# A change to a kernel

A Trainium2 kernel in raw Bass. Each change is traced through the code before it is run; then its result is given, and at the end why.

## The inputs

From the reference program:

~~~python
D_MODEL = 1024
BATCH = 1
SEQ = 1024
DEPTH = 2
N_EVEN = (DEPTH + 1) // 2
N_ODD = DEPTH // 2
NORM_EPS = 1e-5
GLA_HEADS = 4
GLA_DK = 64
GLA_DV = 128
GLA_KEY = GLA_HEADS * GLA_DK
GLA_VAL = GLA_HEADS * GLA_DV
GLA_GATE_RANK = 16
GLA_GATE_NORMALIZER = 16.0
GLA_CHUNK = 64
RWKV_HEADS = 8
RWKV_HEAD = 64
RWKV_W = RWKV_HEADS * RWKV_HEAD
RWKV_DECAY_RANK = 64
RWKV_A_RANK = 64
RWKV_LN_EPS = 64e-5
RWKV_SHIFT = 3 * RWKV_W + RWKV_DECAY_RANK + RWKV_A_RANK
MIX0 = GLA_VAL + RWKV_W
SPLIT0 = [GLA_KEY, 2 * GLA_KEY, 2 * GLA_KEY + GLA_VAL,
          2 * GLA_KEY + GLA_VAL + GLA_GATE_RANK,
          2 * GLA_KEY + GLA_VAL + GLA_GATE_RANK + RWKV_SHIFT]
IN0 = 2 * GLA_KEY + GLA_VAL + GLA_GATE_RANK + RWKV_SHIFT + MIX0
SPLIT_RWKV = [RWKV_W, 2 * RWKV_W, 3 * RWKV_W, 3 * RWKV_W + RWKV_DECAY_RANK]
SWA_Q_HEADS = 16
SWA_KV_HEADS = 4
SWA_GROUP = SWA_Q_HEADS // SWA_KV_HEADS
SWA_HEAD = 64
WINDOW = 128
ROPE_DIMS = SWA_HEAD // 4
ROPE_THETA = 500000.0
def setup_inputs(seed: int = 0) -> dict:
    key = jax.random.key(seed)
    ks = jax.random.split(key, 24)
    f32 = jnp.float32
    nrm = lambda k, s: jax.random.normal(k, s, f32)
    return {
        "x": nrm(ks[0], (BATCH, SEQ, D_MODEL)),
        "norm_w": 1.0 + 0.02 * nrm(ks[1], (DEPTH, D_MODEL)),
        "w_in0": nrm(ks[2], (N_EVEN, D_MODEL, IN0)) * D_MODEL ** -0.5,
        "gla_gk_up": nrm(ks[3], (N_EVEN, GLA_GATE_RANK, GLA_KEY)) * GLA_GATE_RANK ** -0.5,
        "gla_gk_bias": 0.1 * nrm(ks[4], (N_EVEN, GLA_KEY)),
        "gla_norm_w": 1.0 + 0.02 * nrm(ks[5], (N_EVEN, GLA_DV)),
        "rwkv_mu": jax.random.uniform(ks[6], (N_EVEN, RWKV_SHIFT), f32),
        "rwkv_w0": jax.random.uniform(ks[7], (N_EVEN, RWKV_W), f32, -4.0, 1.0),
        "rwkv_w_up": nrm(ks[8], (N_EVEN, RWKV_DECAY_RANK, RWKV_W)) * 0.5 * RWKV_DECAY_RANK ** -0.5,
        "rwkv_a0": 0.2 * nrm(ks[9], (N_EVEN, RWKV_W)),
        "rwkv_a_up": nrm(ks[10], (N_EVEN, RWKV_A_RANK, RWKV_W)) * 0.5 * RWKV_A_RANK ** -0.5,
        "rwkv_k_k": 0.85 + 0.05 * nrm(ks[11], (N_EVEN, RWKV_W)),
        "rwkv_k_a": 1.0 + 0.05 * nrm(ks[12], (N_EVEN, RWKV_W)),
        "rwkv_r_k": 0.1 * nrm(ks[13], (N_EVEN, RWKV_HEADS, RWKV_HEAD)),
        "rwkv_ln_w": 1.0 + 0.02 * nrm(ks[14], (N_EVEN, RWKV_W)),
        "rwkv_ln_b": 0.02 * nrm(ks[15], (N_EVEN, RWKV_W)),
        "w_out0": nrm(ks[16], (N_EVEN, MIX0, D_MODEL)) * MIX0 ** -0.5,
        "w_in1": nrm(ks[17], (N_ODD, D_MODEL, IN1)) * D_MODEL ** -0.5,
        "b_in1": 0.02 * nrm(ks[18], (N_ODD, SWA_QKV)),
        "attn_sinks": 0.5 * nrm(ks[19], (N_ODD, SWA_Q_HEADS)),
        "w_out1": nrm(ks[20], (N_ODD, MIX1, D_MODEL)) * MIX1 ** -0.5,
        "b_out1": 0.02 * nrm(ks[21], (N_ODD, D_MODEL)),
        "final_norm_w": 1.0 + 0.02 * nrm(ks[22], (D_MODEL,)),
    }
def setup_inputs(seed=0):
    import zlib
    import numpy as np
    out = dict(_drawn_inputs(seed))
    spreads = {}
    factors = {'gla_gk_bias': 3.512,
     'gla_norm_w': 101.02,
     'rwkv_w_up': 3.812,
     'rwkv_k_k': 71.96,
     'rwkv_k_a': 2.891,
     'rwkv_ln_w': 128.466,
     'rwkv_ln_b': 118.995,
     'b_in1': 106.64,
     'attn_sinks': 200.0,
     'b_out1': 47.891,
     'final_norm_w': 22.606,
     'rwkv_r_k': 8.0,
     'w_in1': 4.582,
     'w_out1': 4.341}
    for name, (base, spread) in spreads.items():
        noise = np.random.default_rng([zlib.crc32(name.encode()), seed]).standard_normal(out[name].shape)
        drawn = base * np.exp(spread * noise) if base else spread * noise
        out[name] = __import__('jax').numpy.asarray(drawn.astype(out[name].dtype))
    for name, factor in factors.items():
        out[name] = (out[name] * factor).astype(out[name].dtype)
    return out
~~~

## The kernel

This version passes the check below. Parts that the changes do not touch are left out, as marked.

~~~python
import math
from contextlib import ExitStack
import concourse.bass as bass
from concourse import mybir
F = mybir.dt.float32
FR = mybir.dt.float32r
I32 = mybir.dt.int32
ALU = mybir.AluOpType
ACT = mybir.ActivationFunctionType
AX = mybir.AxisListType
ds = bass.ds
P = 128
T = 1024
# ... lines 14 to 16 left out
C = 64
NC = T // C
HB = 512
PAIRS = 4
GP = 2
LEVELS = 6
# ... lines 23 to 44 left out
def trunk(nc, x, w0t, wup, gkup, wout0, w1t, wv1, bv1, wout1, par, bout1, fnorm, ident_d, istack_d, bdones_d,
          maska_d, scan_d, maskd_d, maskb_d, cos_d, sin_d, band_d, out):
    root = ExitStack()
    with root:
        def sb(name, shape, dt=F, ctx=root):
            return ctx.enter_context(nc.sbuf_tensor(name, shape, dt))
# ... lines 51 to 53 left out
        banks = root.enter_context(nc.psum_tensor("ps", [P, 8, HB], F))
        PS = [banks[:, i, :] for i in range(8)]
# ... lines 56 to 67 left out
        rows = {n: sem("rows_" + n) for n in ("done", "added", "normed")}
# ... lines 69 to 71 left out
        def norm_transpose(rows, normed, scratch, high, low, norm_name, load=None, extra_load=None,
# ... lines 73 to 79 left out
            scaled, turned, kept_act, kept_dve, eps_set = norm_sems.values()
# ... lines 81 to 83 left out
            with nc.Block() as block:
                @block.sync
                def _(sp):
                    if rows is not None:
                        for t in range(TT):
                            sp.dma_start(rows[:, t, :], load[:, t, :]).then_inc(row_in[t], 16)
# ... lines 90 to 96 left out
                def _(act):
                    act.wait_ge(eps_set, again + 1)
                    for t in range(TT if rows is not None else 0):
# ... lines 100 to 102 left out
                        act.activation(scratch, rows[:, t, :], ACT.Square, accum_out=ms[:, t:t + 1]).then_inc(squared, 1)
# ... lines 104 to 106 left out
                    for g in range(2 * TT):
                        half, k = divmod(g, KT)
                        act.wait_ge(turned, g0 + g + 1)
# ... lines 110 to 112 left out
                def _(dve):
                    dve.memset(eps, EPS).then_inc(eps_set, 1)
                    for t in range(TT if rows is not None else 0):
# ... lines 116 to 118 left out
                        dve.tensor_scalar(rows[:, t, :], rows[:, t, :], rs[:, t:t + 1], None, ALU.mult).then_inc(scaled, 1)
# ... lines 120 to 129 left out
                def _(pe):
                    pe.wait_ge(const_in, 16 * 3)
                    for g in range(16):
# ... lines 133 to 140 left out
                        last.then_inc(turned, 1)
        VQ = sb("VQ", [P, KT, T])
        GV = sb("GV", [P, 4, T])
        AR = sb("AR", [P, 2, PAIRS, T])
# ... lines 145 to 151 left out
        with layer0:
            BK = sb("BK", [P, 2, PAIRS, T], ctx=layer0)
# ... lines 154 to 197 left out
            with loop:
                chunks0(nc, sb, sem, loop, banks, AR, VT, VQ, GV, G, GG, small, ident, istack, bdones, maska_d, maskd_d,
# ... lines 200 to 246 left out
def project0(nc, sem, PS, HNH, HNL, WA, WBK, WRAW, WH, WL, parts, wup_sb, xw, gk_sb, gkup, spills,
# ... lines 248 to 282 left out
    with nc.Block() as block:
# ... lines 284 to 371 left out
        def _(act):
            def keep(n, dst, func, **kw):
                act.wait_ge(tile_done, n + 1)
                for h in range(2):
                    ins = act.activation(dst[:, h * HB:(h + 1) * HB], tile_bank[n % 2][h][:], func, **kw)
                ins.then_inc(tile_kept, 1)
# ... lines 378 to 385 left out
            for p in range(PAIRS):
# ... lines 387 to 390 left out
                for j, bias in enumerate(("w0", "a0")):
                    act.wait_ge(low_done, 2 * p + j + 1)
                    for h in range(2):
                        ins = act.activation((sw, sa)[j][:, h * HB:(h + 1) * HB], PS[4 + 2 * j + h][:], ACT.Sigmoid,
                                             bias=col(bias, p))
                    ins.then_inc(low_kept, 1)
# ... lines 397 to 407 left out
                for h in range(2):
                    ins = act.activation(nrm[:, h * HB:(h + 1) * HB], PS[4 + h][:], ACT.Sqrt)
                ins.then_inc(kk_nrm, 1)
# ... lines 411 to 414 left out
            for h in range(2):
                ins = act.activation(mixd[0:16, h * HB:(h + 1) * HB], tile_bank[W0_GLOW % 2][h][0:16, :], ACT.Copy)
            ins.then_inc(glow_kept, 1)
            act.wait_ge(glow_kept, 1)
            act.activation(small[:, 57:58], small[:, 57:58], ACT.Copy).then_inc(tile_kept, 1)
            for j in range(GP):
                z = (nrm, cum)[j]
                act.wait_ge(gz_done, j + 1)
                for h in range(2):
                    ins = act.activation(z[:, h * HB:(h + 1) * HB], PS[4 + 2 * j + h][:], ACT.Identity, bias=col("gk_bias", j))
                ins.then_inc(gz_kept, 1)
# ... lines 426 to 447 left out
        def _(dve):
            count = [0]
            def link(ins):
                count[0] += 1
                ins.then_inc(chain, 1)
                dve.wait_ge(chain, count[0])
            def mix(n, mu, dst, t=mixd):
# ... lines 455 to 457 left out
                dve.scalar_tensor_tensor(out=dst, in0=t, scalar=mu, in1=raw[:, 1:T + 1],
                                         op0=ALU.mult, op1=ALU.add).then_inc(mixed, 1)
# ... lines 460 to 476 left out
            for p in range(PAIRS):
# ... lines 478 to 498 left out
                dve.tensor_tensor(BK[:, 0, p, :], kk, e2, ALU.mult).then_inc(pair_done, 1)
# ... lines 500 to 517 left out
def chunks0(nc, sb, sem, ctx, banks, AR, VT, VQ, GV, G, GG, small, ident, istack, bdones, maska_d, maskd_d, maskb_d,
            SG, col, spills, spilled, w_dram, w_in, x_dram, row_in, row_turn, h1_dram, h1_out, wv1, wv_in, w1t, w1_in,
            W1, WV, rms, rows, H1):
    def buf(name, shape, dt=F):
        return sb(name, shape, dt, ctx=ctx)
    ND = T // P
    HEADS = 2 * PAIRS
    JOIN = LEVELS - 2
    B = C // 2
    QTR = [(e, b, slice(e * C + b * B, e * C + (b + 1) * B)) for e in range(2) for b in range(2)]
    def half(i):
# ... lines 529 to 534 stand in the diff
        return buf(f"shared{kept[0]}", [P, *shape])
    maska = buf("maska", [P, 2, C])
    near = buf("near", [P, LEVELS, B], I32)
    first = buf("first", [P, C], I32)
    BK = [buf(f"BKS{i}", [P, 2, PAIRS, P]) for i in range(2)]
    QK = [buf(f"QKS{i}", [P, 2, GP, P]) for i in range(2)]
    GVS = buf("GVS", [P, 2 * GP, P])
    WO = [VQ[:, PAIRS:2 * PAIRS, :], buf("WO1", [P, PAIRS, T])[:, :, :]]
    RB, OT = (buf(n, [P, PAIRS, P]) for n in ("RB", "OT"))
    BA, AK = ([GV[:, 2 * m + i, :].rearrange("p (a q k t) -> p a q k t", a=2, q=PAIRS, k=2) for i in range(2)]
              for m in range(2))
    TM = [shared(HEADS, B) for _ in range(JOIN + 1)]
    X, T21 = shared(HEADS, B), shared(HEADS, B)
# ... lines 548 to 560 stand in the diff
    GA = [buf(f"GA{i}", [P, 2, GP, C]) for i in range(2)]
    GS = [buf(f"GS{i}", [P, GP, P]) for i in range(3)]
    GKP, GKT = buf("GKP", [P, GP, P]), buf("GKT", [P, GP, P])
    GVT, GO = (buf(n, [P, 2 * GP, P]) for n in ("GVT", "GO"))
    osum, ovar, gss = small[:, 0:8], small[:, 8:16], small[:, 16:20]
    leps, geps = small[:, 20:21], small[:, 21:22]
    ms, mb, rs, eps = small[:, 32:40], small[:, 40:48], small[:, 48:56], small[:, 24:25]
    bank = [banks[:, i, :] for i in range(8)]
# ... lines 569 to 575 stand in the diff
             "g_squared g_reduced g_rooted g_inverted g_scaled affine biased gated out_done out_added row_half")
    s = {n: sem("c_" + n) for n in names.split()}
    s.update(rms)
    s.update(rows)
    def after(eng, name, n):
        if n > 0:
            eng.wait_ge(s[name], n)
    turn_no = {}
    for p in range(ND + 2):
        for name, d, there in (("v", p, p < ND), ("s", p, p < ND), ("k", p, p < ND),
                               ("o", p - 2, 0 <= p - 2), ("b", p, p < ND),
                               ("gv", p, p < ND), ("go", p - 1, 0 <= p - 1 < ND), ("gk", p, p < ND)):
            if there:
                turn_no[name, d] = len(turn_no) + 1
    def tokens(d, e=None, b=None):
        at = d * P + (0 if e is None else e * C) + (0 if b is None else b * B)
        return slice(at, at + (P if e is None else C if b is None else B))
    with nc.Block() as block:
        @block.sync
        def _(sp):
            sp.dma_start(maska[:], maska_d).then_inc(s["masks_in"], 16)
            sp.dma_start(maskd, maskd_d).then_inc(s["masks_in"], 16)
            sp.dma_start(maskb, maskb_d[:, 0]).then_inc(s["masks_in"], 16)
            def load_keys(d):
                sp.dma_start(BK[d % 2][:], spills[0][d]).then_inc(s[f"bk_in{d % 2}"], 16)
# ... lines 601 to 613 left out
            for p in range(ND + 3):
                if 2 <= p + 1 < ND:
                    sp.wait_ge(s["k_prod"], p)
# ... lines 617 to 619 left out
                    sp.wait_ge(s["qs_prod"], p)
# ... lines 621 to 628 left out
                if p + 1 < ND:
                    sp.wait_ge(s["turned"], turn_no["gv", p])
# ... lines 631 to 641 left out
        def _(pool):
            def scale_keys(dst, src, g, d, turn, done):
                if d:
                    pool.wait_ge(s["turned"], turn_no[turn, d - 1])
                pool.wait_ge(s[f"{'qk' if turn == 'gk' else 'bk'}_in{d % 2}"], 16 * (d // 2 + 1))
                n = dst.shape[1]
                pool.tensor_tensor(dst[:].rearrange("p q (e t) -> p q e t", e=2),
                                   src.rearrange("p q (e t) -> p q e t", e=2),
                                   g[:, :, 2 * d:2 * d + 2].unsqueeze(3).to_broadcast([P, n, 2, C]), ALU.mult
                                   ).then_inc(s[done], 1)
# ... lines 652 to 659 left out
            def scale_output(d):
                after(pool, "o_inverted", d + 1)
                if d:
                    pool.wait_ge(s["turned"], turn_no["o", d - 1])
# ... lines 664 to 670 left out
            def bonus(d):
                after(pool, "gated", d - 2)
                if d:
                    pool.wait_ge(s["turned"], turn_no["s", d - 1])
                pool.wait_ge(s[f"bk_in{d % 2}"], 16 * (d // 2 + 1))
                pool.tensor_tensor(OT[:], AR[:, 1, :, tokens(d)], BK[d % 2][:, 1], ALU.mult).then_inc(s["rk"], 1)
            def gate_output(d):
                after(pool, "affine", d + 1)
                pool.wait_ge(s["turn_kept"], turn_no["s", d])
                pool.tensor_tensor(OT[:], OT[:], VT[:, :, tokens(d)], ALU.add).then_inc(s["biased"], 1)
# ... lines 681 to 685 left out
            for b in GA:
                ins = pool.memset(b[:], 0.0)
            ins.then_inc(s["zeroed"], 1)
# ... lines 689 to 711 left out
        def _(pe):
            turns = [0]
            def heads():
                return ((a, q, a * PAIRS + q) for q in range(PAIRS) for a in range(2))
            def turn(count, src):
                after(pe, "turn_kept", turns[0])
                turns[0] += 1
# ... lines 719 to 730 stand in the diff
                after(pe, "ba_kept", d + 1)
                after(pe, "x0_kept", d + 1)
                pe.wait_ge(s[f"qk_in{d % 2}"], 16 * (d // 2 + 1))
# ... lines 734 to 739 stand in the diff
                    for e in range(2):
                        for a in range(2):
                            last = pe.matmul(bank[a][half(e), P + j * C:P + (j + 1) * C], QK[d % 2][half(a), 1, j, half(e)],
                                             QK[d % 2][half(a), 0, j, half(e)], start=True, stop=True)
                last.then_inc(s["a_prod"], 1)
            def join(d, l):
# ... lines 746 to 750 left out
                for a, q, h in heads():
                    for e, b, rows in QTR:
                        last = pe.matmul(bank[4][rows, h * B:(h + 1) * B], BA[d % 2][rows, a, q, 0, b * B:(b + 1) * B],
# ... lines 754 to 781 left out
            def extend_halves(d):
                after(pe, "t21_kept", d + 1)
                after(pe, "xt_kept", JOIN * (d + 1))
                for a, q, h in heads():
                    for e in range(2):
                        upper, lower = QTR[2 * e][2], QTR[2 * e + 1][2]
                        last = pe.matmul(bank[6][upper, h * C + B:(h + 1) * C], T21[lower, h, :],
                                         XT[d % 2][lower, h, B:C], start=True, stop=True)
                last.then_inc(s["x12_prod"], 1)
            def read_state(d, e):
                c = 2 * d + e
                after(pe, "s_kept", c)
                if e == 0:
# ... lines 795 to 809 stand in the diff
                for a, q, h in heads():
                    pe.matmul(bank[3][half(a), q * C:(q + 1) * C], KS[d % 2][half(e), q, a, :], VS[d % 2][half(e), q, a, :],
                              start=(q == 0), stop=False, skip_group_check=True)
            def add_solved(d, e):
# ... lines 814 to 820 stand in the diff
                after(pe, "ak_kept", min(d + 2, ND))
                for q in range(PAIRS):
                    for e in range(2):
                        for a in range(2):
                            last = pe.matmul(bank[a][half(e), q * C:(q + 1) * C], AR[half(a), 1, q, tokens(d, e)],
# ... lines 826 to 847 stand in the diff
                after(pe, "turn_kept", turn_no["gk", d])
                for j in range(GP):
                    for e in range(2):
                        for a in range(2):
                            last = pe.matmul(bank[e][half(a), j * P:(j + 1) * P], GKT[half(e), j, half(a)],
                                             GVT[half(e), 2 * j + a, :], start=True, stop=True)
                last.then_inc(s["gls_prod"], 1)
            def gla_state_output(d):
                after(pe, "gs_kept", 2 * d + 2)
                for j in range(GP):
                    for e in range(2):
                        for a in range(2):
                            last = pe.matmul(bank[a][half(e), j * P:(j + 1) * P], QK[d % 2][half(a), 0, j, half(e)],
                                             GS[(2 * d + e) % 3][half(a), j, :], start=(j == 0), stop=False,
                                             skip_group_check=True)
                last.then_inc(s["qs_prod"], 1)
            def gla_near_output(d):
# ... lines 865 to 870 left out
                last.then_inc(s["go_prod"], 1)
            def bonus_sums(d):
# ... lines 873 to 876 left out
                for q in range(PAIRS):
                    last = pe.matmul(bank[7][:, q * P:(q + 1) * P], RB[:, q, :], OT[:, q, :], start=True, stop=True)
                last.then_inc(s["turned"], 1)
            def output_products(d, h, ks):
                if not 0 <= d < ND:
                    return
                for k in ks:
                    if k == 0:
                        pe.wait_ge(s["gated"], d + 1)
                        pe.wait_ge(s["turn_kept"], turn_no["go", d])
                        after(pe, "out_added", 2 * d + h)
                        if d == 0 and h == 0:
                            for loaded in w_in:
                                pe.wait_ge(loaded, 16)
                    last = pe.matmul(bank[5][:], SG[:, k, tokens(d)], WO[k // PAIRS][:, k % PAIRS, h * HB:(h + 1) * HB],
# ... lines 892 to 898 stand in the diff
                ahead, back = n < ND, 0 <= o < ND
                normed = 0 <= o - 1 < ND
                if back:
                    read_state(o, 0)
                output_products(o - 2, 1, (0,))
                if ahead:
                    join(n, 1)
                output_products(o - 2, 1, (1,))
                if back:
                    gla_state(o)
                if ahead:
# ... lines 910 to 939 left out
                if back:
                    read_state(o, 1)
                if ahead:
                    extend(n, 3)
                if back:
                    add_keys(o, 1)
                    solve(o, 1)
                if ahead:
# ... lines 948 to 954 stand in the diff
                if ahead:
                    after(pe, "b_scaled", n + 1)
                    turn(PAIRS, lambda q: BP[:, q, :])
                    extend(n, 4)
                output_products(o - 1, 0, (0,))
                if back:
                    after(pe, "go_kept", o + 1)
                    state_output(o)
                if ahead:
                    pe.wait_ge(s["gv_in"], 16 * (n + 1))
                    turn(2 * GP, lambda q: GVS[:, q, :])
                output_products(o - 1, 0, (1,))
                if back:
# ... lines 968 to 979 stand in the diff
                if back:
                    after(pe, "g_scaled", o + 1)
                    turn(2 * GP, lambda q: GO[:, q, :])
                if n + 1 < ND:
                    near_and_gla(n + 1)
                output_products(o - 1, 0, (6, 7))
                if ahead:
# ... lines 987 to 989 left out
        def _(dve):
            def keep_cross(dst, d, prod, done):
                after(dve, prod, d + 1)
                dve.tensor_tensor(dst[d % 2].rearrange("p a q k t -> p a q (k t)"),
                                  PAIR.rearrange("p a (q k) -> p a q k", q=PAIRS),
                                  maska[:].rearrange("p k t -> p (k t)").unsqueeze(1).unsqueeze(1)
                                  .to_broadcast([P, 2, PAIRS, P]), ALU.mult).then_inc(s[done], 1)
# ... lines 997 to 1001 left out
            def keep_products(d):
                after(dve, "a_prod", d + 1)
                dve.copy_predicated(TM[0][:].rearrange("p (a q) t -> p a q t", a=2),
                                    near[:, 0].unsqueeze(1).unsqueeze(1).to_broadcast([P, 2, PAIRS, B]),
                                    PAIR[:, :, 0:P].rearrange("p a (q t) -> p a q t", q=PAIRS))
                dve.copy_predicated(GA[d % 2][:], maska[:, 1].unsqueeze(1).unsqueeze(1).to_broadcast([P, 2, GP, C]).bitcast(I32),
                                    PAIR[:, :, P:2 * P].rearrange("p a (j t) -> p a j t", j=GP)).then_inc(s["ga_kept"], 1)
            def keep_join(d, l):
                after(dve, "t_prod", (JOIN + 1) * d + l)
                dve.copy_predicated(TM[l][:], near[:, l].unsqueeze(1).to_broadcast([P, HEADS, B]),
                                    bank[4][:, 0:HEADS * B].rearrange("p (h t) -> p h t", h=HEADS)).then_inc(s["tm_kept"], 1)
            def right_side(d, e):
# ... lines 1014 to 1021 stand in the diff
                after(dve, "s_decayed", c + 1)
                dve.tensor_tensor(S[(c + 1) % 4][:].rearrange("p q v -> p (q v)"), SD[:].rearrange("p q v -> p (q v)"),
                                  bank[3][:, 0:PAIRS * C], ALU.add).then_inc(s["s_kept"], 1)
            def new_gla_state(d):
                after(dve, "gls_prod", d + 1)
                for e in range(2):
# ... lines 1028 to 1030 left out
                    for j in range(GP):
                        ins = dve.scalar_tensor_tensor(out=GS[(c + 1) % 3][:, j, :], in0=GS[c % 3][:, j, :],
                                                       scalar=GG[:, j, c:c + 1], in1=bank[e][:, j * P:(j + 1) * P],
                                                       op0=ALU.mult, op1=ALU.add)
                    ins.then_inc(s["gs_kept"], 1)
            def centre(d):
# ... lines 1037 to 1042 left out
                dve.scalar_tensor_tensor(out=OC[:].rearrange("p (a q) v -> p a q v", a=2),
                                         in0=osum.rearrange("p (a q) -> p a q", a=2).unsqueeze(3).to_broadcast([P, 2, PAIRS, C]),
                                         scalar=-1.0 / C, in1=o.rearrange("p a (q v) -> p a q v", q=PAIRS),
                                         op0=ALU.mult, op1=ALU.add).then_inc(s["o_centred"], 1)
            def variance(d):
                after(dve, "o_squared", d + 1)
                dve.tensor_reduce(ovar, OQ[:], AX.X, ALU.add).then_inc(s["o_reduced"], 1)
# ... lines 1050 to 1052 left out
            def gla_norm_of(d):
                after(dve, "g_squared", d + 1)
                dve.tensor_reduce(gss, GQ, AX.X, ALU.add).then_inc(s["g_reduced"], 1)
# ... lines 1056 to 1061 left out
            def gate_gla(d):
                dve.wait_ge(s["turned"], turn_no["go", d])
                sg = SG[:, 0:4, tokens(d)]
                dve.scalar_tensor_tensor(out=sg, in0=bank[7][:].rearrange("p (h t) -> p h t", h=2 * GP), scalar=col("gla_norm"),
                                         in1=sg, op0=ALU.mult, op1=ALU.mult).then_inc(s["turn_kept"], 1)
            def keep_bonus(d):
                dve.wait_ge(s["turned"], turn_no["s", d])
                dve.wait_ge(s["turned"], turn_no["v", d])
                v = VT[:, :, tokens(d)]
                dve.tensor_tensor(v, v, bank[7][:].rearrange("p (q t) -> p q t", q=PAIRS), ALU.mult
                                  ).then_inc(s["turn_kept"], 1)
# ... lines 1073 to 1087 left out
            dve.memset(bank[6][:], 0.0).then_inc(s["spare_zero"], 1)
# ... lines 1089 to 1093 left out
            dve.tensor_tensor(eye, istack[:, 0:B], istack[:, B:C], ALU.add).then_inc(s["masks_set"], 1)
# ... lines 1095 to 1100 left out
            for p in range(ND + 3):
                n, o = p, p - 1
                ahead, back = n < ND, 0 <= o < ND
# ... lines 1104 to 1135 left out
                if n + 1 < ND:
                    keep_cross(BA, n + 1, "b_prod", "ba_kept")
                    keep_first_turned(n + 1)
                if back:
# ... lines 1140 to 1143 left out
        @block.scalar
        def _(act):
            def keep(dst, src, done):
                act.activation(dst, src, ACT.Copy).then_inc(s[done], 1)
            def keep_turn(dst, name, d):
# ... lines 1149 to 1154 stand in the diff
                after(act, "xt_prod", JOIN * d + l)
                keep(flat(XT[d % 2]), bank[6][:], "xt_kept")
            def keep_t21(d):
                after(act, "t_prod", (JOIN + 1) * (d + 1))
                keep(flat(T21), bank[4][:, 0:HEADS * B], "t21_kept")
            def keep_x12(d):
                after(act, "x12_prod", d + 1)
# ... lines 1162 to 1171 stand in the diff
            def root_gla(d):
                after(act, "g_reduced", d + 1)
                act.activation(gss, gss, ACT.Sqrt, scale=1.0 / P, bias=geps).then_inc(s["g_rooted"], 1)
            def root_output(d):
                after(act, "o_reduced", d + 1)
                act.activation(ovar, ovar, ACT.Sqrt, scale=1.0 / C, bias=leps).then_inc(s["o_rooted"], 1)
            def affine(d):
                act.wait_ge(s["turned"], turn_no["o", d])
                after(act, "gated", d)
                act.wait_ge(s["turned"], turn_no["s", min(d + 2, ND - 1)])
                for q in range(PAIRS):
                    ins = act.activation(OT[:, q, :], bank[7][:, q * P:(q + 1) * P], ACT.Identity,
                                         scale=col("ln_w", q), bias=col("ln_b", q))
                ins.then_inc(s["turn_kept"], 1)
                act.wait_ge(s["turn_kept"], turn_no["o", d])
                act.activation(small[:, 57:58], small[:, 57:58], ACT.Copy).then_inc(s["affine"], 1)
# ... lines 1188 to 1210 left out
            act.activation(XT0[:], istack[:].unsqueeze(1).to_broadcast([P, HEADS, C]), ACT.Copy).then_inc(s["presets"], 1)
            for p in range(ND + 3):
                n, o = p, p - 1
                ahead, back = n < ND, 0 <= o < ND
# ... lines 1215 to 1219 left out
                if back:
                    keep_solved(o, 0)
                if ahead:
                    keep_turn(VS[n % 2][:].rearrange("p q a v -> p (q a v)"), "v", n)
                    keep_x(n, 2)
                    keep_turn(KS[n % 2][:].rearrange("p q a v -> p (q a v)"), "k", n)
                if back:
                    keep_gla(o)
                if normed:
                    affine(o - 1)
                if ahead:
                    keep_x(n, 3)
                if back:
# ... lines 1233 to 1239 stand in the diff
                if ahead:
                    keep_turn(GVT[:].rearrange("p h v -> p (h v)"), "gv", n)
                    keep_t21(n)
                    keep_key_values(n)
                    keep_x12(n)
                    keep_turn(GKT[:].rearrange("p j v -> p (j v)"), "gk", n)
# ... lines 1246 to 1258 left out
def out_project(nc, sem, PS, A, AH, AL, WH, WL, R, tables, tables_dram, small, scratch, out, split, rms, r, rows,
# ... lines 1260 to 1266 left out
    with nc.Block() as block:
# ... lines 1268 to 1276 left out
        def _(pe):
            pe.wait_ge(split, 2 * KT)
            for t in range(TT):
# ... lines 1280 to 1286 left out
                last.then_inc(s["done"], 1)
        @block.gpsimd
        def _(pool):
            pool.wait_ge(s["tables_in"], 32)
            for t in range(TT):
                pool.wait_ge(row_in[t], 16 * turn)
                pool.tensor_tensor(R[:, t, :], R[:, t, :], BO, ALU.add).then_inc(s["biased"], 1)
        @block.scalar
        def _(act):
            def high(t):
                if t >= 2:
                    act.wait_ge(s["done"], t - 1)
                act.activation(AH[:, t % 2], A[:, :, t * P:(t + 1) * P], ACT.Copy).then_inc(s["high"], 1)
# ... lines 1300 to 1309 left out
        def _(dve):
# ... lines 1311 to 1322 left out
            for t in range(TT):
                dve.wait_ge(s["biased"], t + 1)
                dve.wait_ge(s["done"], t + 1)
                for h in range(2):
                    cols = slice(h * HB, (h + 1) * HB)
                    ins = dve.tensor_tensor(R[:, t, cols], R[:, t, cols], PS[2 * (t % 4) + h][:], ALU.add)
                ins.then_inc(s["added"], 1)
# ... lines 1330 to 1334 left out
def project_values(nc, sem, PS, HNH, HNL, WVH, WVL, BV, KTT, V1, band, band_d, band_in, rope_in, extra_pool):
    v_done, v_kept = sem("p1_v_done"), sem("p1_v_kept")
    with nc.Block() as block:
# ... lines 1338 to 1344 left out
        def _(pe):
            for t in range(TT):
                if t >= 2:
                    pe.wait_ge(v_kept, t - 1)
                tokens = slice(t * P, (t + 1) * P)
                products3(pe, PS[4 + t % 2][:, 0:256], lambda k: (HNH[:, k, tokens], WVH[:, k, :]),
                          lambda k: (HNL[:, k, tokens], WVL[:, k, :]), KT).then_inc(v_done, 1)
        @block.vector
        def _(dve):
# ... lines 1354 to 1356 left out
            for t in range(TT):
                dve.wait_ge(v_done, t + 1)
                dve.tensor_tensor(V1[:, t + 1, :], PS[4 + t % 2][:, 0:256], BV[:], ALU.add).then_inc(v_kept, 1)
def project1(nc, sem, PS, HNH, HNL, W1, WH, WL, COS, SIN, SW, QT, KTT, SG1, small, w1t, col, w_in, w_turns, parts,
# ... lines 1361 to 1367 left out
    with nc.Block() as block:
# ... lines 1369 to 1405 left out
        def _(act):
            def keep(n, dst, func, **kw):
                act.wait_ge(tile_done, n + 1)
                for h in range(2):
                    ins = act.activation(dst[:, h * HB:(h + 1) * HB], PS[2 * (n % 2) + h][:], func, **kw)
                ins.then_inc(tile_kept, 1)
# ... lines 1412 to 1419 left out
        def _(dve):
            count = [0]
            def link(ins):
                count[0] += 1
                ins.then_inc(chain, 1)
# ... lines 1425 to 1441 left out
def attend(nc, sb, sem, ctx, staged, QH, QL, KH, KL, PS, QT, KTT, V1, SG1, band, band_in, small, col, ident, free,
# ... lines 1443 to 1445 left out
    SC, PR, PT = (b.rearrange("p (u a k) -> p u a k", u=2, a=2) for b in free[0:3])
# ... lines 1447 to 1455 left out
    with nc.Block() as block:
        def after(eng, name, n, plain=False):
            if not isinstance(n, int) or n > 0:
                eng.wait_ge(s[name], n)
                if plain:
                    eng.sem_inc(s["step"], 1)
# ... lines 1462 to 1499 left out
        def _(pe):
            def scores(g, j, u):
                after(pe, "scored", g - 1)
                for a in range(2):
                    rows = slice(a * C, (a + 1) * C)
# ... lines 1505 to 1508 left out
            def turn_probs(t, j):
# ... lines 1510 to 1515 left out
                last.then_inc(s["turned"], 1)
# ... lines 1517 to 1549 left out
        def _(act):
            def body(n, u, turn, steps):
                for j in steps:
# ... lines 1553 to 1557 left out
                    for a in range(2):
                        h = 2 * j + a
                        ins = act.activation(PR[:, j % 2, a, :], SC[:, j % 2, a, :], ACT.Exp, scale=-1.0, bias=nm[:, h:h + 1],
                                             accum_out=rs[:, h:h + 1])
                    ins.then_inc(s["exped"], 1)
# ... lines 1563 to 1568 left out
        def _(dve):
            def heads(b):
                return slice(2 * HT * b, 2 * HT * (b + 1))
            def mask_and_max(g, j, first):
                after(dve, "s_prod", g + 1, plain=True)
                after(dve, "exped", g - 1, plain=True)
                for a in range(2):
                    h = 2 * j + a
                    ins = dve.tensor_tensor_reduce(SC[:, j % 2, a, :], PS[2 * (j % 2) + a][:, 0:2 * P],
                                                   band[:, 0 if first else 1, :], -1.0, nsink[:, h:h + 1],
                                                   ALU.add, ALU.min, nm[:, h:h + 1])
                ins.then_inc(s["scored"], 1)
# ... lines 1581 to 1588 left out
            def denominators(half, b):
                after(dve, "es_exp", half + 1)
                dve.tensor_tensor(es[:, heads(b)], es[:, heads(b)], rs[:, heads(b)], ALU.add).then_inc(s["es_added"], 1)
                dve.wait_ge(s["es_added"], half + 1)
                dve.reciprocal(es[:, heads(b)], es[:, heads(b)]).then_inc(s["es_ready"], 1)
# ... lines 1594 to 1624 left out
def _layout(inputs):
# ... lines 1626 to 1644 left out
    heads = [order[i * C] // C for i in range(16)]
# ... lines 1646 to 1668 left out
    one = np.arange(P)
# ... lines 1670 to 1676 left out
    maskd = np.zeros((P, LEVELS, C), np.int32)
# ... lines 1678 to 1686 left out
    half = 8
# ... lines 1688 to 1717 left out
~~~

## The check

Each version is built for the chip and then run in the instruction-level simulator with its race detector on. The run must end, and the outputs must be finite and agree with the reference within bounds. A version can fail by a data race, a semaphore race, a deadlock, NaN or inf, wrong values, a read of memory that it has not written, or a refusal by the build. The simulator fills memory that was never written with NaN and refuses most reads of bytes that still belong to an earlier tile.

## Change 1, to the kernel above

~~~diff
--- before.py
+++ after.py
@@ -529,6 +529,8 @@
         return slice(i * C, (i + 1) * C)
     def flat(b):
         return b[:].rearrange("p h t -> p (h t)")
+    def swapped(e, a):
+        return half(e ^ a)
     kept = [0]
     def shared(*shape):
         kept[0] += 1
@@ -548,13 +550,13 @@
     XT0 = shared(HEADS, C)
     XT = [buf(f"XTL{i}", [P, HEADS, C]) for i in range(2)]
     VS, KS, BT = ([buf(f"{n}{i}", [P, PAIRS, 2, C]) for i in range(2)] for n in ("VS", "KS", "BT"))
-    AKV, RR, U = (buf(n, [P, HEADS, C]) for n in ("AKV", "RR", "U"))
+    AKV, RR, U = (buf(n, [P, 2, PAIRS, C]) for n in ("AKV", "RR", "U"))
     S = [buf(f"S{i}", [P, PAIRS, C]) for i in range(4)]
     SD = buf("SD", [P, PAIRS, C])
     KP, BP = shared(PAIRS, P), shared(PAIRS, P)
     OC, SQ = buf("OC", [P, HEADS, C]), buf("CSQ", [P, HEADS, C])
     OQ, GQ = SQ, SQ[:].rearrange("p h v -> p (h v)").rearrange("p (h v) -> p h v", v=P)
-    maskd = RR[:].rearrange("p h v -> p (h v)")[:, 0:LEVELS * C].rearrange("p (l t) -> p l t", t=C).bitcast(I32)
+    maskd = RR[:].rearrange("p e q v -> p (e q v)")[:, 0:LEVELS * C].rearrange("p (l t) -> p l t", t=C).bitcast(I32)
     maskb = OC[:].rearrange("p h v -> p (h v)")[:, 0:2 * C].rearrange("p (h t) -> p h t", h=2).bitcast(I32)
     OB = buf("OB", [P, PAIRS, 2, C])
     eye = OB[:, 0, 0, 0:B]
@@ -569,7 +571,7 @@
     PAIR, STATE = banks[:, 0:2, :], banks[:, 2:4, :]
     names = ("bk_in0 bk_in1 qk_in0 qk_in1 gv_in masks_in masks_set zeroed presets spare_zero "
              "b_prod a_prod k_prod t_prod x_prod xt_prod x12_prod as_prod u_prod m_prod akv_prod rs_prod o_prod "
-             "gls_prod qs_prod go_prod turned "
+             "ko_prod akv0_prod gls_prod qs_prod go_prod turned "
              "ba_kept x0_kept ga_kept ak_kept tm_kept x_kept xt_kept t21_kept x12_kept rr_kept u_kept s_kept akv_kept "
              "turn_kept gs_kept go_kept k_scaled b_scaled gk_scaled s_decayed rk "
              "o_summed o_centred o_squared o_reduced o_rooted o_inverted o_scaled "
@@ -719,12 +721,12 @@
                 for q in range(count):
                     last = pe.transpose(bank[7][:, q * P:(q + 1) * P], src(q), ident[:])
                 last.then_inc(s["turned"], 1)
-            def cross(d, left, done):
+            def cross(d, left, done, side):
                 pe.wait_ge(s[f"bk_in{d % 2}"], 16 * (d // 2 + 1))
                 for q in range(PAIRS):
                     for e in range(2):
                         for a in range(2):
-                            last = pe.matmul(bank[a][half(e), q * P:(q + 1) * P], left[half(a), q, half(e)],
+                            last = pe.matmul(bank[a][side(e, a), q * P:(q + 1) * P], left[half(a), q, half(e)],
                                              AR[half(a), :, q, tokens(d, e)], start=True, stop=True)
                 last.then_inc(s[done], 1)
             def near_and_gla(d):
@@ -734,6 +736,7 @@
                 for q in range(PAIRS):
                     for e, b, rows in QTR:
                         for a in range(2):
+                            rows = slice((e ^ a) * C + b * B, (e ^ a) * C + (b + 1) * B)
                             pe.matmul(bank[a][rows, q * B:(q + 1) * B], AR[half(a), 0, q, tokens(d, e, b)],
                                       BK[d % 2][half(a), 0, q, e * C + b * B:e * C + (b + 1) * B], start=True, stop=True)
                 for j in range(GP):
@@ -795,15 +798,16 @@
                     after(pe, "akv_kept", d + 1)
                 for q in range(PAIRS):
                     for a in range(2):
-                        last = pe.matmul(bank[2 + a][half(e), q * C:(q + 1) * C], AR[half(a), 0, q, tokens(d, e)],
+                        last = pe.matmul(bank[2][swapped(e, a), q * C:(q + 1) * C], AR[half(a), 0, q, tokens(d, e)],
                                          S[c % 4][half(a), q, :], start=True, stop=True)
                 last.then_inc(s["as_prod"], 1)
             def solve(d, e):
                 c = 2 * d + e
                 after(pe, "x12_kept", d + 1)
                 for a, q, h in heads():
-                    last = pe.matmul(bank[2][half(e), h * C:(h + 1) * C], XT[d % 2][half(e), h, :], RR[half(e), h, :],
-                                     start=True, stop=True)
+                    side = swapped(e, a)
+                    last = pe.matmul(bank[2][side, (PAIRS + q) * C:(PAIRS + q + 1) * C], XT[d % 2][side, h, :],
+                                     RR[side, e, q, :], start=True, stop=True)
                 last.then_inc(s["u_prod"], 1)
             def add_keys(d, e):
                 after(pe, "rr_kept", 2 * d + e + 1)
@@ -814,7 +818,8 @@
                 c = 2 * d + e
                 after(pe, "u_kept", c + 1)
                 for a, q, h in heads():
-                    last = pe.matmul(bank[3][half(a), q * C:(q + 1) * C], BT[d % 2][half(e), q, a, :], U[half(e), h, :],
+                    side = swapped(e, a)
+                    last = pe.matmul(bank[3][half(a), q * C:(q + 1) * C], BT[d % 2][side, q, a, :], U[side, e, q, :],
                                      start=False, stop=True, skip_group_check=True)
                 last.then_inc(s["m_prod"], 1)
             def state_output(d):
@@ -826,22 +831,40 @@
                                              S[(2 * d + e) % 4][half(a), q, :], start=(q == 0), stop=False,
                                              skip_group_check=True)
                 last.then_inc(s["rs_prod"], 1)
+            def key_output(d, a, q):
+                for e in range(2):
+                    last = pe.matmul(bank[a][half(e), q * C:(q + 1) * C], AK[d % 2][half(e), a, q, 1, :],
+                                     VS[d % 2][half(e), q, a, :], start=False, stop=False, skip_group_check=True)
+                return last
+            def solved_output(d, a, q):
+                for e in range(2):
+                    side = swapped(e, a)
+                    last = pe.matmul(bank[a][half(e), q * C:(q + 1) * C], BA[d % 2][side, a, q, 1, :], U[side, e, q, :],
+                                     start=False, stop=True, skip_group_check=True)
+                return last
             def near_output(d):
                 after(pe, "rs_prod", d + 1)
-                for a, q, h in heads():
-                    for left, right in ((AK[d % 2][:, a, q, 1, :], VS[d % 2][:, q, a, :]),
-                                        (BA[d % 2][:, a, q, 1, :], U[:, h, :])):
-                        for e in range(2):
-                            last = pe.matmul(bank[a][half(e), q * C:(q + 1) * C], left[half(e)], right[half(e)],
-                                             start=False, stop=True, skip_group_check=True)
+                for q in range(PAIRS):
+                    last = key_output(d, 1, q)
+                last.then_inc(s["ko_prod"], 1)
+            def rest_of_output(d):
+                after(pe, "ko_prod", d + 1)
+                for q in range(PAIRS):
+                    key_output(d, 0, q)
+                    solved_output(d, 1, q)
+                for q in range(PAIRS):
+                    last = solved_output(d, 0, q)
                 last.then_inc(s["o_prod"], 1)
-            def key_values(d):
-                after(pe, "ak_kept", d + 1)
-                for a, q, h in heads():
+            def key_values(d, a):
+                if a:
+                    after(pe, "akv0_prod", d + 1)
+                else:
+                    after(pe, "ak_kept", d + 1)
+                for q in range(PAIRS):
                     for e in range(2):
-                        last = pe.matmul(bank[2][half(e), h * C:(h + 1) * C], AK[d % 2][half(e), a, q, 0, :],
-                                         VS[d % 2][half(e), q, a, :], start=True, stop=True)
-                last.then_inc(s["akv_prod"], 1)
+                        last = pe.matmul(bank[2][swapped(e, a), (e * PAIRS + q) * C:(e * PAIRS + q + 1) * C],
+                                         AK[d % 2][half(e), a, q, 0, :], VS[d % 2][half(e), q, a, :], start=True, stop=True)
+                last.then_inc(s["akv_prod" if a else "akv0_prod"], 1)
             def gla_state(d):
                 after(pe, "ga_kept", min(d + 2, ND))
                 after(pe, "o_centred", d)
@@ -892,7 +915,7 @@
                                      start=(k == 0), stop=(k == KT - 1))
                     if k == KT - 1:
                         last.then_inc(s["out_done"], 1)
-            cross(0, BK[0][:, 0], "b_prod")
+            cross(0, BK[0][:, 0], "b_prod", swapped)
             near_and_gla(0)
             for p in range(ND + 3):
                 n, o = p, p - 1
@@ -948,7 +971,7 @@
                     after(pe, "go_kept", n)
                     if n == 0:
                         after(pe, "ga_kept", 1)
-                    cross(n, BK[n % 2][:, 1], "k_prod")
+                    cross(n, BK[n % 2][:, 1], "k_prod", lambda e, a: half(e))
                     join(n, 4)
                 if back:
                     add_solved(o, 1)
@@ -968,12 +991,16 @@
                     near_output(o)
                 if ahead:
                     join_halves(n)
-                    key_values(n)
+                    key_values(n, 0)
+                if back:
+                    rest_of_output(o)
+                if ahead:
+                    key_values(n, 1)
                 output_products(o - 1, 0, (2, 3))
                 if n + 1 < ND:
                     after(pe, "ak_kept", n + 1)
                     after(pe, "o_centred", o + 1)
-                    cross(n + 1, BK[(n + 1) % 2][:, 0], "b_prod")
+                    cross(n + 1, BK[(n + 1) % 2][:, 0], "b_prod", swapped)
                 if ahead:
                     extend_halves(n)
                 output_products(o - 1, 0, (4, 5))
@@ -1014,8 +1041,8 @@
                 c = 2 * d + e
                 after(dve, "as_prod", c + 1)
                 after(dve, "akv_kept", d + 1)
-                dve.tensor_tensor(RR[half(e)].rearrange("p (a q) v -> p a (q v)", a=2), STATE[half(e), :, 0:PAIRS * C],
-                                  AKV[half(e)].rearrange("p (a q) v -> p a (q v)", a=2), ALU.add).then_inc(s["rr_kept"], 1)
+                dve.tensor_tensor(RR[:, e].rearrange("p q v -> p (q v)"), bank[2][:, 0:PAIRS * C],
+                                  AKV[:, e].rearrange("p q v -> p (q v)"), ALU.add).then_inc(s["rr_kept"], 1)
             def new_state(d, e):
                 c = 2 * d + e
                 after(dve, "m_prod", c + 1)
@@ -1149,6 +1176,13 @@
                 act.wait_ge(s["turned"], turn_no[name, d])
                 n = GP if name == "gk" else PAIRS
                 keep(dst, bank[7][:, 0:n * P], "turn_kept")
+            def keep_decayed(d):
+                act.wait_ge(s["turned"], turn_no["b", d])
+                b = bank[7].rearrange("p (q a v) -> p q a v", q=PAIRS, a=2)
+                act.activation(BT[d % 2][:, :, 0, :], b[:, :, 0, :], ACT.Copy)
+                for e in range(2):
+                    ins = act.activation(BT[d % 2][half(1 - e), :, 1, :], b[half(e), :, 1, :], ACT.Copy)
+                ins.then_inc(s["turn_kept"], 1)
             def keep_x(d, l):
                 after(act, "x_prod", JOIN * d + l)
                 keep(flat(X), bank[4][:, HEADS * B:2 * HEADS * B], "x_kept")
@@ -1162,10 +1196,10 @@
                 keep(XT[d % 2][:, :, B:C], bank[6][:].rearrange("p (h t) -> p h t", h=HEADS)[:, :, B:C], "x12_kept")
             def keep_solved(d, e):
                 after(act, "u_prod", 2 * d + e + 1)
-                keep(U[half(e)].rearrange("p h v -> p (h v)"), bank[2][half(e), :], "u_kept")
+                keep(U[:, e].rearrange("p q v -> p (q v)"), bank[2][:, PAIRS * C:2 * PAIRS * C], "u_kept")
             def keep_key_values(d):
                 after(act, "akv_prod", d + 1)
-                keep(flat(AKV), bank[2][:], "akv_kept")
+                keep(AKV[:].rearrange("p e q v -> p (e q v)"), bank[2][:], "akv_kept")
             def keep_gla(d):
                 after(act, "go_prod", d + 1)
                 keep(GO[:].rearrange("p (j a) v -> p a j v", a=2), PAIR[:, :, 0:GP * P].rearrange("p a (j v) -> p a j v", j=GP), "go_kept")
@@ -1233,7 +1267,7 @@
                     keep_solved(o, 1)
                 square_row(o - 2)
                 if ahead:
-                    keep_turn(BT[n % 2][:].rearrange("p q a v -> p (q a v)"), "b", n)
+                    keep_decayed(n)
                     keep_x(n, 4)
                 if back:
                     root_gla(o)
~~~

### Trace

1. Hunks in order.
 - `swapped(e, a)` returns `half(e ^ a)`.
 - `AKV, RR, U` become `[P, 2, PAIRS, C]`; `maskd` re-views `RR`.
 - Semaphores `ko_prod` and `akv0_prod` are added.
 - `cross` takes `side`; `near_and_gla` overrides `rows`.
 - `read_state` moves to bank 2, columns 0:256; `solve` moves to bank 2, columns 256:512.
 - `add_solved` reads `BT[side]` and `U[side, e]`.
 - `near_output` is split into a=1 keys and `rest_of_output`.
 - `key_values` is split by `a`.
 - The main loop reorders these calls.
 - `right_side`, `keep_solved`, `keep_key_values` and a new `keep_decayed` follow the layout.

2. Shapes. Old `[P, 8, 64]` and new `[P, 2, 4, 64]` are both 2048 bytes per partition, so space is unchanged. `maskd` takes 6*64 = 384 of 512 elements, as an int32 view. The names string has its spaces. Two more semaphores are taken. The complete total is not printed, but growth is two.

3. Layout of BA. `cross(…, swapped)` writes `bank[a][half(e^a)]`: for a=0, chunk e sits in half e; for a=1, in half 1-e. `near_and_gla` gives a=1, e=0, b=1 rows 96:128, the same half. `keep_cross` and `keep_products` keep partitions in place. Could a mask differ between halves? The masks were applied to chunk 0 in the lower and chunk 1 in the upper half, with chunk-local indices, and `to_broadcast` runs over a and q only. The mask construction is left out; the old use required the same local triangle in both halves. `join` pairs `BA[rows]` with `bank[4][rows]`, and `extend_halves` pairs `upper` with `lower` for both e, so each half is self-contained. The hidden part of the inverse is not printed. XT for a=1 therefore lies in the swapped half, as `solve` expects.

4. Right side, e=0: a=0 goes to half 0 and a=1 to half 1, columns q*64. e=1: a=0 goes to half 1 and a=1 to half 0. All 128 partitions × 256 columns are written, and `right_side` reads exactly these. `key_values` writes columns (e*4+q)*64 in `swapped(e, a)`; over both a and e this fills bank 2, so `AKV[:, e]` matches. `solve` contracts `XT[side, h]` with `RR[side, e, q]` into `bank[2][side, (4+q)*64…]`, and `keep_solved` copies 256:512 to `U[:, e]`. Indices agree, with nothing unwritten.

5. BT. `keep_decayed` writes a=0 straight, and for a=1 `BT[half(1-e), :, 1]` from `b[half(e), :, 1]`. For e=0, side is half 1, which holds chunk 0. `add_solved` at a=1, e=0 reads half 1: right. The copies read PSUM on ScalarE into SBUF with 64 partitions starting at 0 or 64, dtype F. Only the third carries `turn_kept`, one increment as before. The Trainium skill gives ScalarE's queue as strict FIFO, so the last copy closes the earlier ones, and `affine` has the same form with four.

6. Do different row tiles meet in one bank × quadrant? The Trainium skill (PSUM page) names that collision between TensorE writes, so each bank is checked.
 - Bank 2, `key_values`: row tile e writes half e at a=0 and half 1-e at a=1. Conflict between the two passes; `after(pe, "akv0_prod", d + 1)` separates them, and the increment rides on the last a=0 matmul.
 - Bank 2, `read_state(d,1)`: tile a writes half 1-a, then `solve` uses tile side to half side. Between them is `add_keys`, with `rr_kept` ≥ 2d+2, which follows `as_prod`.
 - Bank 2, solve to `read_state(d,1)`: `s_kept` ≥ 2d+1 implies `m_prod`, hence `u_kept`. Solve to `key_values(n,0)`: `add_solved(o,1)` has waited `u_kept` 2o+2. `key_values` to `read_state`: `akv_kept`.
 Within one pass the two tiles use different halves, which the skill reports as clean by quadrant in its measurements.

7. Bank 3: `add_keys` uses tile e into half a; `add_solved` uses tile e^a into half a. At a=1 these differ. Of the waits printed between them, `u_kept` ≥ c+1 is the one that orders them. `add_keys` precedes `solve`, and matmuls complete in program order per the TensorE page, so `u_prod` and then `u_kept` imply that the keys landed. For e=0 the calls are hidden, but `solve` has no `rr_kept` wait of its own and rests on `add_keys` being before it. Flags: `start=(q == 0)` clears each half once, then all adds go to covered columns.

8. Banks 0 and 1: `state_output` uses tile a, then `rs_prod` is waited. Keys a=1 use tile e into half e; solved a=1 uses tile 1-e into half e. `ko_prod` ≥ d+1 is waited before `solved_output(d, 1, q)`. For a=0, keys and solved both use tile e into half e, and bank 0 was released by the `rs_prod` wait. Columns q*64 accumulate on bits that `state_output` set. The final `o_prod` sits on the last a=0 matmul, after all others.

9. Reads against rewrites after the delay. At p=0 `back` is false; `key_values(0,0)` gives `akv0_prod`=1 and the second pass waits 1. At p=4, n=4, o=3: `rest_of_output(3)` reads BA[1], AK[1], VS[1], U. BA[1] is rewritten for 5 after `b_prod` 6, whose `cross` is issued later on the same queue. AK[1], VS[1] and U change at p=5 after later PE products. At p=8, `ahead` is false, and rest waits `ko_prod` 9-1=8: eight near outputs have run (o=0..7). Counts meet.
 AKV: ACT overwrites it for n after `akv_prod`, behind `add_solved(o,1)`, which implies `rr_kept` 2o+2. RR[:, e] is rewritten after `as_prod`, past the previous `solve`.

10. Can the later `o_prod` close a cycle? `join_halves(n)` and `key_values(n,0)` now precede it. The latter needs `ak_kept` n+1, already awaited by `state_output` as min(o+2, ND). `join_halves` is left out; `keep_x(n, 4)` on ACT precedes `root_gla(o)`, and `tm_kept` for level 4 was needed by `extend(n, 4)` earlier. `akv_prod` needs only `ko_prod` and `akv0_prod`, both PE's own. `cross(n+1)` still waits `o_centred` o+1, after `o_prod`. No cycle appears in the printed waits.

11. Weighing: every moved operand matches its producer, and each clash of row tiles has a wait. The riskiest new access is `solved_output(d, 1, q)` into bank 1 after the a=1 keys, closed by `after(pe, "ko_prod", d + 1)`; the next is `add_solved` on bank 3, closed through `u_kept`. Remaining doubt lies in the unprinted inverse and `join_halves` waits. The forecast is that the check is met.

Verdict before the run: it passes the check (chance of passing: 84 in 100).

### Result

The version passed the check. It also gave the right result on a Trainium2 chip.

## Why change 1 passed

A near version failed with a data race:

~~~text
PsumBankConflict: PSUM bank conflict (core 0): PE WRITE(ps) and the earlier PE WRITE(ps) both use PSUM bank 2, partitions 64-95, and nothing orders them: the earlier instruction is PE instruction #2026 and engine PE is only synchronized with PE instructions through #1972. PSUM collision: two Tensor Engine matmuls from different row tiles (stationary operands at SBUF partitions 64 and 0, tiling mode 64x64) write the same PSUM bank quadrant (partitions 64-127 and 64-127) without ordering. The PE array runs different row tiles of one tiling mode concurrently; on trn2 this is NRT error 1004 (PSUM_COLLISION) at 4 or more fp32 columns per matmul and silently wrong sums at 1-2 columns.
[cut]
~~~

From that version to this one:

~~~diff
--- before.py
+++ after.py
@@ -572,5 +572,5 @@
     names = ("bk_in0 bk_in1 qk_in0 qk_in1 gv_in masks_in masks_set zeroed presets spare_zero "
              "b_prod a_prod k_prod t_prod x_prod xt_prod x12_prod as_prod u_prod m_prod akv_prod rs_prod o_prod "
-             "ko_prod gls_prod qs_prod go_prod turned "
+             "ko_prod akv0_prod gls_prod qs_prod go_prod turned "
              "ba_kept x0_kept ga_kept ak_kept tm_kept x_kept xt_kept t21_kept x12_kept rr_kept u_kept s_kept akv_kept "
              "turn_kept gs_kept go_kept k_scaled b_scaled gk_scaled s_decayed rk "
@@ -856,11 +856,14 @@
                     last = solved_output(d, 0, q)
                 last.then_inc(s["o_prod"], 1)
-            def key_values(d):
-                after(pe, "ak_kept", d + 1)
-                for a, q, h in heads():
+            def key_values(d, a):
+                if a:
+                    after(pe, "akv0_prod", d + 1)
+                else:
+                    after(pe, "ak_kept", d + 1)
+                for q in range(PAIRS):
                     for e in range(2):
-                        last = pe.matmul(bank[2][swapped(e, a), (e * PAIRS + q) * C:(e * PAIRS + q + 1) * C], AK[d % 2][half(e), a, q, 0, :],
-                                         VS[d % 2][half(e), q, a, :], start=True, stop=True)
-                last.then_inc(s["akv_prod"], 1)
+                        last = pe.matmul(bank[2][swapped(e, a), (e * PAIRS + q) * C:(e * PAIRS + q + 1) * C],
+                                         AK[d % 2][half(e), a, q, 0, :], VS[d % 2][half(e), q, a, :], start=True, stop=True)
+                last.then_inc(s["akv_prod" if a else "akv0_prod"], 1)
             def gla_state(d):
                 after(pe, "ga_kept", min(d + 2, ND))
@@ -989,8 +992,9 @@
                 if ahead:
                     join_halves(n)
+                    key_values(n, 0)
                 if back:
                     rest_of_output(o)
                 if ahead:
-                    key_values(n)
+                    key_values(n, 1)
                 output_products(o - 1, 0, (2, 3))
                 if n + 1 < ND:
~~~

The weak place is `key_values` writing `bank[2][swapped(e, a), …]` with stationary `AK[d % 2][half(e), a, q, 0, :]`. Row tile 0 writes half 0 at a=0 and half 1 at a=1; tile 64 does the reverse. The near version ran both in one `heads()` loop with no wait: for one q, (a=0, e=1) is tile 64 into partitions 64-127, and (a=1, e=0), the next matmul, is tile 0 into 64-127. The message names bank 2, stationary partitions 64 and 0, and partitions 64-127. It does not name the function, but the two versions differ only in `key_values`, its semaphore and its calls, and this pair fits all the details.

This version runs all of a=0 first, increments `akv0_prod` on the last matmul, and waits `after(pe, "akv0_prod", d + 1)` before any a=1 matmul. `rest_of_output(o)` fills the gap when `back` holds. Inside one pass each tile keeps its own half. The same exchange in `rest_of_output` is closed by `after(pe, "ko_prod", d + 1)` for bank 1, while bank 0 keeps tile e on half e.

The deciding rule comes from the message and the Trainium skill's PSUM page: different row tiles of one tiling mode must not write one bank × quadrant unordered. Queue order does not suffice.

The trace in hindsight. The forecast was right. Step 6 decided it: "`after(pe, "akv0_prod", d + 1)` separates them" is the very line the near version lacks. One false step in the argument: 6, "which the skill reports as clean by quadrant". The skill's clean measurement is for two different engines. For row tiles the AWS guide it quotes bars different row tiles from one bank at the same time, while its measured collision is per bank × quadrant. The checker and the chip run accept different halves here. A slip without effect is in step 5: only the two a=1 copies of `keep_decayed` cover 64 partitions, while the first, `BT[d % 2][:, :, 0, :]`, covers all 128.

Step 10 rested on left-out lines for `join_halves` and `extend`, and step 3 for the inverse. The pass and the correct chip result settle those doubts for this kernel.

To carry over. When a layout change makes the output half depend on something other than the matmul's row tile, list each pair of row tiles of one tiling mode reaching one PSUM bank × quadrant and find a semaphore wait or an explicit drain on TensorE between them, inside a single loop as well as between functions.
